# A change to a kernel

A Trainium2 kernel in Tile. Each change is traced through the code before it is run; then its result is given, and at the end why.

## The inputs

From the reference program:

~~~python
D_MODEL = 1024
BATCH = 1
SEQ = 512
DEPTH = 1
GRID_W = 64
HEAD_DIM = 64
A_HEADS = D_MODEL // (2 * HEAD_DIM)
A_KV_HEADS = A_HEADS // 4
A_WINDOW = 128
A_BLOCK = 128
B_HEADS = D_MODEL // (2 * HEAD_DIM)
B_KH_MAX = 8
B_KW = 16
D_FF = 4 * D_MODEL
EPS = 1e-6
A_WIDTH = A_HEADS * HEAD_DIM
A_KV_WIDTH = A_KV_HEADS * HEAD_DIM
B_WIDTH = B_HEADS * HEAD_DIM
IN_WIDTH = A_WIDTH + 2 * A_KV_WIDTH + 3 * B_WIDTH + 2 * D_MODEL
DEPTH_2 = 2
N_Q_HEADS = 8
N_KV_HEADS = 2
GQA_GROUP = N_Q_HEADS // N_KV_HEADS
ATTN_WIDTH = N_Q_HEADS * HEAD_DIM
KV_WIDTH = N_KV_HEADS * HEAD_DIM
N_CONV_GROUPS = 8
CONV_WIDTH = N_CONV_GROUPS * HEAD_DIM
MIX_WIDTH = ATTN_WIDTH + CONV_WIDTH
CONV_K = 3
WINDOW = 128
BLOCK = 128
D_FF_2 = 2816
NORM_EPS = 1e-6
Q_END = ATTN_WIDTH
K_END = Q_END + KV_WIDTH
V_END = K_END + KV_WIDTH
CB_END = V_END + CONV_WIDTH
CC_END = CB_END + CONV_WIDTH
CH_END = CC_END + CONV_WIDTH
IN_WIDTH_2 = CH_END
_drawn_inputs = setup_inputs
def setup_inputs(seed=0):
    out = dict(first_inputs(seed))
    for name, value in second_inputs(seed + 1).items():
        if name != "x":
            out[name + "_2"] = value
    return out
def setup_inputs(seed=0):
    import zlib
    import numpy as np
    out = dict(_drawn_inputs(seed))
    spreads = {}
    factors = {'norm_mix': 5.75,
     'b_gate': 21.407,
     'sink': 8.0,
     'rpb': 4.143,
     'attn_sink_2': 3.43,
     'norm_mlp': 6.297}
    for name, (base, spread) in spreads.items():
        noise = np.random.default_rng([zlib.crc32(name.encode()), seed]).standard_normal(out[name].shape)
        drawn = base * np.exp(spread * noise) if base else spread * noise
        out[name] = __import__('jax').numpy.asarray(drawn.astype(out[name].dtype))
    for name, factor in factors.items():
        out[name] = (out[name] * factor).astype(out[name].dtype)
    return out
~~~

## The kernel

This version passes the check below. Parts that the changes do not touch are left out, as marked.

~~~python
from contextlib import ExitStack
import numpy as np
import concourse.bass as bass
import concourse.tile as tile
from concourse import mybir
from concourse._compat import with_exitstack
F32 = mybir.dt.float32
F32R = mybir.dt.float32r
AF = mybir.ActivationFunctionType
ALU = mybir.AluOpType
PSUM = bass.MemoryType.PSUM
P = 128
S = 512
H = S // 2
D = 1024
KC = D // P
HD = 64
EPS = 1e-6
BIG = 1.0e30
QS = HD ** -0.5
UNIT = 1024
RAW_BUFS = 5
# ... lines 23 to 28 stand in the diff
VEC = {v: i for i, v in enumerate(VEC_NAMES)}
V_BG = 8 * len(VEC_NAMES)
V_CV = V_BG + 16
V_N = V_CV + 24
PRODUCTS = (1, 2, 6, 7, 5, 4, 3)
# ... lines 34 to 46 left out
    ends = np.cumsum(sizes)
    return [list(range(e - n, e)) for e, n in zip(ends, sizes)]
SLICES1 = cut([4, 4, 6, 6, 6, 6])
SLICES2 = cut([4, 6, 6, 6])
# ... lines 51 to 60 stand in the diff
        places, done = 3 * len(ps), 0
        for i, p in enumerate(ps):
            for j, group in enumerate(((1, 2), (6, 7), (5, 4))):
                steps += [("P", p, k) for k in group]
                upto = len(atoms) * (3 * i + j + 1) // places
                steps += atoms[done:upto]
# ... lines 67 to 75 stand in the diff
def pairs2(ms):
    return list(ms)
def _two_heads(base, c):
    a = np.arange(HD)
# ... lines 80 to 82 left out
def weight_plan():
    rows = np.arange(D)
# ... lines 85 to 87 left out
    def tile_(key, arr, layer, r, c, parts=(0, 1)):
        blocks[key] = (arr, layer, r, [c])
        items.extend((key, p) for p in parts)
    for key in MIX1_HEAD + FILL_AB + GB_ORDER:
        kind = key[0]
        if kind in ("pa", "pb"):
            tile_(key, "w_proj_a" if kind == "pa" else "w_proj_b", 0, attn_rows if kind == "pa" else half, _block(0, key[1]))
        elif kind == "qa":
            tile_(key, "w_in", 0, rows, _two_heads(0, key[1]))
# ... lines 97 to 103 stand in the diff
            if step[0] in ("P", "R"):
                key = (name,) + step[:2]
                blocks[key] = (None, layer, rows, ups(step[1]))
                items.append((key, step[2]))
            elif step[0] == "D":
                key = (name, "D", step[1], step[2])
                blocks[key] = (down, layer, np.concatenate([_block(0, k) for k in slices[step[1]]]), [_block(0, step[2])])
                items.append((key, step[3]))
    ffn("mlp", SLICES1, pairs1, lambda m: [("w_up", _block(0, m)), ("w_up", _block(0, m + 1))], "w_down", 0)
    for l in range(2):
        for f in ("ffn1", "ffn2"):
            ffn((l, f), SLICES2, pairs2, lambda m, f=f: [(f"{f}_wg_2", _block(0, m)), (f"{f}_wu_2", _block(0, m))],
                f"{f}_wd_2", l)
            if f == "ffn2":
                break
            for key in MIX2_HEAD + FILL_C:
# ... lines 120 to 126 stand in the diff
        if key in where:
            continue
        arr, layer, r, cols = blocks[key]
        if arr is None:
            where[key] = [(len(units), 0), (len(units) + 1, 0)]
            units += [[(name, layer, r, c)] for name, c in cols]
        else:
            w = len(r)
            last = units[-1] if units else None
            if last and not pair_unit(last, blocks) and sum(len(b[2]) for b in last) + w <= UNIT:
                where[key] = [(len(units) - 1, sum(len(b[2]) for b in last))]
# ... lines 138 to 150 left out
def mask_b():
    out = np.zeros((P, 2, 48), np.float32)
    for v, i in enumerate((0, 3)):
# ... lines 154 to 158 left out
    return out.reshape(P, 2 * 48)
@with_exitstack
def two_blocks(ctx, tc, plan, xT, wstream, vecs, sinks, rpb_g, dists, masks, outT):
    nc = tc.nc
    items, blocks, units, where = plan
    cst = ctx.enter_context(tc.tile_pool(name="cst", bufs=1))
    raw_p = ctx.enter_context(tc.tile_pool(name="raw", bufs=RAW_BUFS))
    wt_p = ctx.enter_context(tc.tile_pool(name="wt", bufs=RING))
    ft_p = ctx.enter_context(tc.tile_pool(name="ft", bufs=5))
    at_p = ctx.enter_context(tc.tile_pool(name="at", bufs=3))
    sm_p = ctx.enter_context(tc.tile_pool(name="sm", bufs=3))
    acc_p = ctx.enter_context(tc.tile_pool(name="acc", bufs=3, space=PSUM))
    y_p = ctx.enter_context(tc.tile_pool(name="yp", bufs=1, space=PSUM))
    sp_p = ctx.enter_context(tc.tile_pool(name="sp", bufs=2, space=PSUM))
    ctx.enter_context(tc.manual_schedule())
    xt = cst.tile([P, KC, S], F32, name="xt")
    x = [xt[:, n, :] for n in range(KC)]
    slot = [cst.tile([P, S], F32R, name=f"r{n}") for n in range(50)]
    pth = cst.tile([P, 768], F32R, name="pth")
    ptl = cst.tile([P, 768], F32R, name="ptl")
    slot += [pth[:, :S], ptl[:, :S]]
    inv = cst.tile([P, S], F32, name="inv")
    inv2 = cst.tile([P, S], F32, name="inv2")
    vec = cst.tile([P, V_N], F32, name="vec")
    ident = cst.tile([P, P], F32, name="ident")
    ones = cst.tile([P, P], F32, name="ones")
    onec = cst.tile([P, 1], F32, name="onec")
    dummy = cst.tile([P, 1], F32, name="dummy")
    epst = cst.tile([P, 1], F32, name="epst")
    dst = cst.tile([P, 640], F32, name="dst")
    msk = cst.tile([P, 2, 48, 1], F32, name="msk")
    snk = cst.tile([P, 3, 8], F32, name="snk")
    nsnk = cst.tile([P, 3, 8], F32, name="nsnk")
    hbg = cst.tile([P, 16], F32, name="hbg")
    gfg = cst.tile([P, KC], F32, name="gfg")
    sqa = inv
    free = list(range(16, 52))
    def take(n, late=False):
        ids = [i for i in free if i >= 28] if late else list(free)
        got = ids[:n]
        assert len(got) == n, "no free slot"
        for i in got:
            free.remove(i)
        return got
    def give(ids):
        free.extend(ids)
        free.sort()
    def pair_of(ids):
        return slot[ids[0]], slot[ids[1]]
    xh = [slot[2 * n] for n in range(KC)]
    xl = [slot[2 * n + 1] for n in range(KC)]
    xop = list(zip(xh, xl))
    xs = []
    for i in range(4):
        s = slot[7 * i:7 * i + 7]
        lo, hi = slice(0, H), slice(H, S)
        xs.append({"b11": (s[0][:, lo], s[1][:, lo]), "t1": (s[0][:, hi], s[1][:, hi]),
                   "b21": (s[2][:, lo], s[3][:, lo]), "b22": (s[2][:, hi], s[3][:, hi]),
                   "t2": (s[4][:, lo], s[5][:, lo]), "t3": (s[4][:, hi], s[5][:, hi]),
                   "t4": (s[6][:, lo], s[6][:, hi]), "slots": s})
    st = {"unit": 0, "split": 0, "next": 0, "off": 0}
    raw, ready, live, sums_of, uses, combined = {}, {}, set(), {}, {}, set()
    for key, _ in items:
        for u, _ in where[key]:
# ... lines 223 to 229 left out
        r = raw_p.tile([P, UNIT], F32, tag="raw", name=f"raw{u}")
# ... lines 231 to 233 left out
        raw[u] = r
# ... lines 235 to 238 left out
    def combine(idx):
# ... lines 240 to 242 left out
        key, part = items[idx]
# ... lines 244 to 252 left out
    def split_item(idx):
        key, part = items[idx]
        combine(idx)
        h = wt_p.tile([P, S], F32R, tag="wh", name=f"wh{idx}")
        lo = wt_p.tile([P, S], F32R, tag="wl", name=f"wl{idx}")
# ... lines 258 to 275 left out
        for u, _ in where[key]:
# ... lines 277 to 286 left out
    def split_to(idx):
        oldest = min(live) if live else st["next"]
        idx = min(idx, oldest + RING - 1, len(items) - 1)
        while st["split"] <= idx:
            split_item(st["split"])
            st["split"] += 1
    def item(key, part, ahead=None):
# ... lines 294 to 299 left out
    def done(idx):
        live.discard(idx)
        ready.pop(idx)
    class hid_of:
        def __init__(self, hid, ms):
            self.hid, self.ms = hid, ms
        def __len__(self):
            return len(self.ms)
        def __getitem__(self, k):
            return pair_of(self.hid[self.ms[k]])
    class Tile:
        def __init__(self, key, opnd, pool=None):
# ... lines 312 to 318 stand in the diff
            for kc in order:
                part = 0 if kc < parts_of(self.key, 0)[1] else 1
                for p in range(part + 1):
                    if p not in self.got:
                        self.fetch(p)
                h, lo = ready[self.got[part]]
                k0, k1 = parts_of(self.key, part)
                c = slice((kc - k0) * P, (kc - k0) * P + P)
                hx, lx = self.opnd[kc]
                self.n += 1
                end = self.n == len(self.opnd)
                nc.tensor.matmul(self.ps, h[:, c], hx, start=(self.n == 1), stop=False)
                nc.tensor.matmul(self.ps, h[:, c], lx, start=False, stop=False)
                nc.tensor.matmul(self.ps, lo[:, c], hx, start=False, stop=end)
                self.left[part] -= 1
                if self.left[part] == 0:
                    done(self.got[part])
        def mm_part(self, part):
            k0, k1 = parts_of(self.key, part)
            self.mm(range(k0, k1))
    deferred, evacs, spaced = [], [], []
    def flush():
        todo, deferred[:] = deferred[:], []
        for f in todo:
# ... lines 343 to 354 stand in the diff
        def one():
            held["t"] = Tile(key, opnd)
            held["t"].mm_part(0)
        def two():
# ... lines 359 to 365 stand in the diff
        t0 = Tile(keys[0], opnd)
        t0.mm(order[:n_e])
        t1 = Tile(keys[1], opnd)
        t1.mm(order[:n_e])
        if n_e:
            t0.mm(order[n_e:])
            t1.mm(order[n_e:])
        else:
            for t in (t0, t1):
                t.fetch(0)
                t.fetch(1)
            for kc in order:
                t0.mm([kc])
                t1.mm([kc])
        if after:
            second = after()
            t2 = Tile(keys[2], opnd)
            t2.mm(order[:3])
            second()
            evs[0](t0.ps)
            evs[1](t1.ps)
            t2.mm(order[3:])
            evs[2](t2.ps)
        else:
            evs[0](t0.ps)
            evs[1](t1.ps)
    def ft(name):
        return ft_p.tile([P, S], F32, tag="ft", name=name)
    def big(tag, name):
        return at_p.tile([P, 768], F32, tag=tag, name=name)
    def split_act(src, hi, lo):
        nc.scalar.copy(hi, src)
        nc.vector.tensor_tensor(lo, src, hi.bitcast(F32), ALU.subtract)
    def bank(name, wide=False):
        t = sp_p.tile([P, 1024], F32, tag="sp", name=name)
        return t if wide else t[:, :512]
# ... lines 402 to 420 stand in the diff
        add = squares(n, sqa, "a", adder=adder)
        nc.scalar.activation(xh[n], x[n], AF.Copy, scale=g)
# ... lines 423 to 450 stand in the diff
            nc.scalar.activation(s[2], x[n], AF.Copy, scale=g)
            nc.vector.scalar_tensor_tensor(t.rearrange("p (a q) -> p a q", a=2), x[n][:, None, hi].to_broadcast([P, 2, H]), g,
                                           xg.pop(n - 4).rearrange("p (a q) -> p a q", a=2), ALU.mult, ALU.subtract)
            nc.scalar.copy(s[4], t)
            nc.vector.scalar_tensor_tensor(u[:, lo], x[n][:, lo], g, t[:, lo], ALU.mult, ALU.subtract)
            nc.vector.scalar_tensor_tensor(s[3], x[n], g, s[2].bitcast(F32), ALU.mult, ALU.subtract)
            nc.scalar.copy(s[6][:, lo], u[:, lo])
            nc.vector.tensor_tensor(s[5], t, s[4].bitcast(F32), ALU.subtract)
            add = square()
            nc.vector.tensor_tensor(s[6][:, hi], u[:, lo], s[6][:, lo].bitcast(F32), ALU.subtract)
# ... lines 461 to 468 stand in the diff
            for i in range(4):
# ... lines 470 to 475 stand in the diff
        nc.vector.tensor_tensor(dg.rearrange("p (i t) -> p i t", i=4), ident[:, None, :].to_broadcast([P, 4, P]),
                                v4[:, :, None].to_broadcast([P, 4, P]), ALU.mult)
        return dg
    def spread(dg, sp):
        nc.tensor.matmul(sp, ones, dg, start=True, stop=True)
        return sp
    def make_inv(new_bank=bank, copy=True):
        vp = var_of(new_bank("varp"), "a")
        v4 = sm_p.tile([P, 4], F32, tag="v4", name="v4")
        nc.scalar.activation(v4, vp[:, 0:4], AF.Sqrt, bias=epst)
        nc.vector.reciprocal(v4, v4)
        dg = diagonal(v4)
        def second():
            sp = spread(dg, new_bank("spread"))
            if copy:
                nc.scalar.copy(inv, sp)
            return sp
        return second
    def preload(func):
        nc.scalar.activation(dummy, epst, func)
    def vcols(key):
        o = 8 * VEC[key]
        return vec[:, o:o + 8]
    def make_attention(kind, q, k, v, y, bias_of, sink_idx, band):
        def keys(i):
            return [i + b for b in band if 0 <= i + b < 4]
        state = {}
        def qk(s):
# ... lines 504 to 506 left out
            sp = bank(f"s{kind}{s}", True).rearrange("p (g k) -> p g k", g=2)
# ... lines 508 to 531 left out
        def soft(s):
# ... lines 533 to 539 left out
            def rest():
                if sink_idx is not None:
                    nc.vector.tensor_tensor(den[:, 0:2], den[:, 0:2], mx[:, 6:8], ALU.add)
                nc.vector.reciprocal(den[:, 2:4], den[:, 0:2])
                for g in range(2):
                    nc.vector.tensor_scalar(t[:, g, :n], t[:, g, :n], den[:, 2 + g:3 + g], None, ALU.mult)
            return rest
        def tr(s):
            t, mx, n, ks = state[s]
            pp = bank(f"pt{kind}{s}", True)
            pv = pp.rearrange("p (j g q) -> p j g q", g=2, q=P)
            for j in range(len(ks)):
                for g in range(2):
                    nc.tensor.transpose(pv[:, j, g, :], t[:, g, P * j:P * j + P], ident)
            w = 256 * len(ks)
            split_act(pp[:, :w], pth[:, :w], ptl[:, :w])
            state[s] = ks
        def pv_(s):
            c, i = divmod(s, 4)
            ks = state.pop(s)
            if i == 0:
                evacuate()
                flush()
            vh, vl = v(c)
            if i % 2 == 0:
                state["y"] = bank_y(f"y{kind}{s}").rearrange("p (a g q) -> p a g q", a=2, g=2)
            yp = state["y"]
            last = len(ks) - 1
            for jj, j in enumerate(ks):
                blk = slice(P * j, P * j + P)
                pc = slice(256 * jj, 256 * jj + 256)
                out = yp[:, i % 2, :, :].rearrange("p g q -> p (g q)")
                nc.tensor.matmul(out, vh[:, blk], pth[:, pc], start=(jj == 0), stop=False)
                nc.tensor.matmul(out, vh[:, blk], ptl[:, pc], start=False, stop=False)
                nc.tensor.matmul(out, vl[:, blk], pth[:, pc], start=False, stop=(jj == last))
            if i % 2 == 1:
                y(c, i // 2, yp)
        return qk, soft, tr, pv_
    def run_attention(steps, fillers, needs, head=1):
        n = len(steps)
        slots = n + TR_LAG + 1
        hold = [50, 51]
        assert all(i in free for i in hold)
        free[:] = [i for i in free if i not in hold]
        total = sum(f[1] for f in fillers)
        parts, have, cost = [], set(), [0.0]
        queue = list(fillers)
        def fill():
# ... lines 588 to 594 left out
            have.add(key)
        def fill_to(share, slack):
            while (queue or parts) and cost[0] < total * share - slack:
                fill()
        for _ in range(2 * head):
            fill()
        total -= cost[0]
        cost[0] = 0.0
        for s in range(slots):
# ... lines 604 to 617 stand in the diff
                rest = steps[s][1](steps[s][4])
                split_to(st["next"] + 2)
                rest()
            fill_to((s + 1) / slots, 0.05)
        assert not queue and not parts
        evacuate()
        flush()
        give(hold)
    def scaled(ps, name, scale=1.0):
        t = ft(name)
# ... lines 628 to 632 left out
    def scaled_by_columns(ps, name, scale=1.0):
# ... lines 634 to 638 left out
    def ev_split(ids, scale=1.0, turn=scaled):
        def f(ps):
            split_act(turn(ps, "evs", scale), slot[ids[0]], slot[ids[1]])
        return f
    def ev_v(ids, turn=scaled):
        def f(ps):
            t = turn(ps, "evv")
            def to_tokens():
                vp = bank("vtr")
                for j in range(4):
                    nc.tensor.transpose(vp[:, P * j:P * j + P], t[:, P * j:P * j + P], ident)
                split_act(vp, slot[ids[0]], slot[ids[1]])
            deferred.append(to_tokens)
        return f
    def y_plain(ids, frees, when_done=None):
        def f(c, ip, yp):
            if c not in ids:
                ids[c] = take(2, late=True)
            hi, lo = pair_of(ids[c])
            cs = slice(256 * ip, 256 * ip + 256)
            for g in range(2):
                r = slice(HD * g, HD * g + HD)
                src = yp[r, :, g, :]
                nc.scalar.copy(hi[r, cs].rearrange("p (a q) -> p a q", a=2), src)
                nc.vector.tensor_tensor(lo[r, cs].rearrange("p (a q) -> p a q", a=2), src,
                                        hi[r, cs].rearrange("p (a q) -> p a q", a=2).bitcast(F32), ALU.subtract)
            if ip == 1:
                give(frees(c))
                if c == 3 and when_done is not None:
                    when_done.append(True)
        return f
    def ev_res(n, scale, prepare):
        def f(ps):
            nc.vector.scalar_tensor_tensor(x[n], ps, scale, x[n], ALU.mult, ALU.add)
            if prepare:
                prepare(n)
        return f
# ... lines 676 to 683 left out
    for _ in range(RAW_BUFS - 2):
# ... lines 685 to 698 left out
    ar = list(range(KC))
# ... lines 700 to 710 left out
        def f(ps):
            nc.scalar.activation(mg[n], scaled(ps, "evg"), AF.Tanh, scale=0.5, bias=hbg[:, n:n + 1])
        return f
    def ev_pa(n):
        def f(ps):
            nc.vector.scalar_tensor_tensor(mg[n], mg[n], 1.0, ps, ALU.add, ALU.mult)
# ... lines 717 to 719 left out
        def f(ps):
            gbt[n] = t = scaled(ps, f"gb{n}")
            nc.scalar.activation(t, t, AF.Tanh, scale=0.5, bias=hbg[:, 8 + n:9 + n])
        return f
    def fill(key):
        def make():
# ... lines 726 to 732 left out
            ids = take(2)
# ... lines 734 to 740 left out
        def f(c, i):
            if (kind, c) not in bias_cache:
                bt = big("bias", f"al{kind}{c}").rearrange("p (g k) -> p g k", g=2)
                for g in range(2):
                    nc.vector.tensor_scalar(bt[:, g, :w], dst[:, d0:d0 + w], -(2.0 ** -(c + 4 * g + 1)), None, ALU.mult)
                bias_cache[(kind, c)] = bt
            bt = bias_cache[(kind, c)]
            return bt[:, :, P:] if i == 0 else bt
# ... lines 749 to 755 left out
    def rpb_bias(c, i):
# ... lines 757 to 760 left out
        lo, hi = (P, 384) if i == 0 else (0, 256) if i == 3 else (0, 384)
# ... lines 762 to 783 left out
    give([i for c in range(4) for i in ya[c]])
    mo = [take(2, late=True) for _ in range(KC)]
    def ev_pb(n):
        def f(ps):
            t = gbt.pop(n)
            nc.vector.scalar_tensor_tensor(
                t.rearrange("p (r c) -> p r c", r=8), t.rearrange("p (r c) -> p r c", r=8), 1.0,
                ps.rearrange("p (c r) -> p r c", r=8), ALU.add, ALU.mult)
            nc.vector.tensor_tensor(t, mg[n], t, ALU.add)
            nc.gpsimd.dma_start(x[n], xv[:, n, :])
            split_act(t, slot[mo[n][0]], slot[mo[n][1]])
        return f
    for key in GB_ORDER:
        if key[0] == "gb":
            linear(key, xop, ev_gb(key[1]))
# ... lines 799 to 816 stand in the diff
            key = (name, "P", m)
            if p == 1:
                held[m] = {"X": acc_p.tile([P, S], F32, tag="acc", name=f"X{m}"), "g": ft(f"g{m}"), "u": ft(f"u{m}")}
            d = held[m]
            if p in (2, 7):
                d["YZ"] = bank(f"YZ{m}")[:, :H]
            out = d["YZ"] if p in (2, 7, 4) else d["X"][:, :H]
            idx = item(key, p, 0)
            h, l = ready[idx]
            for k in range(4):
                hx, lx = xs[k][A_OF[p]]
                c = slice(P * k, P * k + P)
                first = k == 0 and p in (1, 2, 7)
# ... lines 830 to 841 left out
            elif p == 7:
                nc.scalar.copy(u[:, hi], out)
            elif p == 5:
                nc.scalar.copy(g[:, hi], out)
                nc.vector.tensor_tensor(u[:, hi], u[:, hi], g[:, hi], ALU.add)
            elif p == 4:
                nc.vector.tensor_tensor(u[:, lo], out, u[:, lo], ALU.add)
            else:
                later.extend(finish(m, g, u, out, hid))
                held.pop(m)
# ... lines 852 to 859 stand in the diff
                s = xs[k]["slots"][2 * (j // 2):]
                c = slice(P * k, P * k + P)
                first, skip = j < 2 and k == 0, j >= 2
                nc.tensor.matmul(ps, h[:, c], s[0], start=first, stop=False, skip_group_check=skip)
                nc.tensor.matmul(ps, h[:, c], s[1], start=False, stop=False, skip_group_check=skip)
                nc.tensor.matmul(ps, l[:, c], s[0], start=False, stop=(k == 3), skip_group_check=skip)
            done(idx)
# ... lines 867 to 915 stand in the diff
        nc.vector.scalar_tensor_tensor(g[:, lo], g[:, lo], 0.0, inv[:, lo], ALU.max, ALU.mult)
        nc.vector.scalar_tensor_tensor(u, u, 0.0, inv, ALU.max, ALU.mult)
        nc.scalar.activation(g, g, AF.Square)
        nc.scalar.activation(u, u, AF.Square)
        def split(k, t):
            hid[k] = take(2, late=True)
            split_act(t, *pair_of(hid[k]))
        return [lambda: split(m, g), lambda: split(m + 1, u)]
    def finish_silu(m, g, u, c12, hid):
        lo, hi = slice(0, H), slice(H, S)
        nc.vector.tensor_tensor(g[:, hi], c12, inv[:, hi], ALU.mult)
        nc.vector.tensor_tensor(g[:, lo], g[:, lo], inv[:, lo], ALU.mult)
        nc.vector.tensor_tensor(u, u, inv, ALU.mult)
        def split():
            hid[m] = take(2, late=True)
# ... lines 931 to 938 stand in the diff
        f4 = sm_p.tile([P, 4], F32, tag="f4", name="f4")
        nc.vector.tensor_scalar(v4, vp[:, 4:8], EPS, EPS, ALU.add, ALU.mult)
        nc.vector.tensor_tensor(v4, v4, vp[:, 0:4], ALU.add)
# ... lines 942 to 944 left out
        nc.scalar.activation(f4, vp[:, 4:8], AF.Sqrt, bias=epst)
        def second():
            nc.scalar.copy(inv, spread(dg, bank_y("spread")))
            nc.vector.reciprocal(f4, f4)
            dg2 = diagonal(f4)
            def residual():
                invf = big("bias", "invf")[:, :S]
                nc.scalar.copy(invf, spread(dg2, bank_y("invf")))
                def times(n):
                    return lambda: nc.vector.scalar_tensor_tensor(x[n], x[n], gf[:, n:n + 1], invf, ALU.mult, ALU.mult)
# ... lines 955 to 961 stand in the diff
        cs = [take(2, late=True) for _ in range(4)]
        nc.vector.tensor_tensor(inv2, inv, inv, ALU.mult)
        def tap(j, c):
            o = V_CV + 12 * l + 4 * j + c
            return vec[:, o:o + 1]
        def ev_conv(kind, c):
            def f(ps):
                if kind == "cc":
                    tmp["cc"] = u = ft("cc")
                    nc.vector.tensor_tensor(u, ps, inv2, ALU.mult)
                elif kind == "ch":
                    u = tmp["cc"]
                    nc.vector.tensor_tensor(u, u, ps, ALU.mult)
                    tmp["y"] = yv = ft("cy")
                    nc.scalar.activation(yv, u, AF.Copy, scale=tap(2, c))
                    nc.vector.scalar_tensor_tensor(yv[:, 1:], u[:, :S - 1], tap(1, c), yv[:, 1:], ALU.mult, ALU.add)
                    nc.vector.scalar_tensor_tensor(yv[:, 2:], u[:, :S - 2], tap(0, c), yv[:, 2:], ALU.mult, ALU.add)
                else:
                    b = scaled(ps, "cb")
                    nc.vector.tensor_tensor(b, b, tmp["y"], ALU.mult)
                    split_act(b, *pair_of(cs[c]))
            return f
        def fl(key):
            def make():
                if key[0] == "q":
                    qs[key[1]] = take(2)
# ... lines 988 to 990 left out
        f_c = make_attention(f"c{l}", ids_pair(qs), lambda c: pair_of(ks), lambda c: pair_of(vs),
                             y_plain(ys, lambda c: qs[c] + (ks + vs if c == 3 else [])),
                             alibi(f"c{l}", 384, 256), 1 + l, (-1, 0))
        run_attention([(*f_c, s) for s in range(16)], [fl(k) for k in FILL_C],
# ... lines 995 to 1010 stand in the diff
        (nc.sync if n % 2 else nc.scalar).dma_start(outT[P * n:P * n + P, :], x[n])
    assert st["next"] == len(items)
def kernel(**inputs):
# ... lines 1014 to 1059 left out
~~~

## The check

Each version is built for the chip and then run in the instruction-level simulator with its race detector on. The run must end, and the outputs must be finite and agree with the reference within bounds. A version can fail by a data race, a semaphore race, a deadlock, NaN or inf, wrong values, a read of memory that it has not written, or a refusal by the build. The simulator fills memory that was never written with NaN and refuses most reads of bytes that still belong to an earlier tile. Tile gives a tile its slot at its first write; tiles of one tag take their slots in the order in which the code first writes them, while other ready work may be reordered; a deadlock over slots is found when the kernel is built.

## Change 1, to the kernel above

~~~diff
--- before.py
+++ after.py
@@ -23,6 +23,9 @@
 RING = 7
 AHEAD = 5
 TR_LAG = 2
+NORM = (8, 10)
+ORDER = [0, 1, 4, 2, 5, 3, 6, 7]
+PLAIN = 2
 VEC_NAMES = [("norm_mix", 0), ("norm_mlp", 0), ("norm_final", None),
              ("ffn1_norm_2", 0), ("ffn1_norm_2", 1), ("mix_norm_2", 0), ("mix_norm_2", 1),
              ("ffn2_norm_2", 0), ("ffn2_norm_2", 1), ("final_norm_2", None)]
@@ -51,10 +54,11 @@
 def ffn_order(slices, pairs):
     steps = []
     first = pairs(slices[0])
-    a, b = first[0], first[1]
-    steps += [("R", a, 0), ("R", a, 1), ("R", a, 2), ("norm", 0), ("R", a, 3), ("P", b, 1), ("norm", 1)]
-    steps += [("P", b, k) for k in PRODUCTS[1:]]
-    steps += [("P", p, k) for p in first[2:] for k in PRODUCTS]
+    plain = min(PLAIN, len(first) - 1)
+    todo = [("R", p, j) for p in first[:plain] for j in range(4)]
+    todo += [("P", p, k) for p in first[plain:] for k in PRODUCTS]
+    for i, step in enumerate(todo):
+        steps += [("norm", h) for h in range(2) if NORM[h] == i] + [step]
     for s in range(1, len(slices)):
         ps = pairs(slices[s])
         atoms = [("D", s - 1, n, part) for n in range(KC) for part in range(2)]
@@ -67,9 +71,9 @@
                 done = upto
             steps.append(("P", p, 3))
     s = len(slices) - 1
-    steps += [("D", s, 0, 0), ("D", s, 1, 0)]
-    for n in range(KC):
-        steps += [("D", s, n, 1)] + ([("D", s, n + 2, 0)] if n + 2 < KC else [])
+    steps += [("D", s, n, 0) for n in ORDER[:2]]
+    for i in range(KC):
+        steps += [("D", s, ORDER[i], 1)] + [("D", s, n, 0) for n in ORDER[i + 2:i + 3]]
     return steps
 def pairs1(ms):
     return [ms[i] for i in range(0, len(ms), 2)]
@@ -97,7 +101,7 @@
         else:
             base = {"ka": 512, "va": 640, "qb": 768, "kb": 1280, "vb": 1792, "ga": 2304, "gb": 3328}[kind]
             tile_(key, "w_in", 0, rows, _block(base, key[1] if len(key) > 1 else 0))
-    for n in range(KC):
+    for n in ORDER:
         tile_(("wo", n), "w_out", 0, rows, _block(0, n))
     def ffn(name, slices, pairs, ups, down, layer):
         for step in ffn_order(slices, pairs):
@@ -120,7 +124,7 @@
                 base = {"q": 0, "k": 512, "v": 640, "cb": 768, "cc": 1280, "ch": 1792}[key[0]]
                 tile_((l,) + key, "w_in_2", l, rows, _two_heads(0, key[1]) if key[0] == "q" else
                       _block(base, key[1] if len(key) > 1 else 0))
-            for n in range(KC):
+            for n in ORDER:
                 tile_((l, "wo", n), "w_out_2", l, np.concatenate([attn_rows, 512 + half]), _block(0, n))
     units, where = [], {}
     for key, _ in items:
@@ -312,7 +316,8 @@
             self.key, self.opnd, self.n, self.got = key, opnd, 0, {}
             self.left = [b - a for a, b in (parts_of(key, 0), parts_of(key, 1))]
             pool, tag = pool or (acc_p, "acc")
-            self.ps = pool.tile([P, S], F32, tag=tag, name="_".join(str(k) for k in key).replace("(", "").replace(")", ""))
+            name = "_".join(str(k) for k in key).replace("(", "").replace(")", "")
+            self.ps = bank(name) if tag == "sp" else pool.tile([P, S], F32, tag=tag, name=name)
         def fetch(self, part):
             self.got[part] = item(self.key, part)
         def mm(self, order):
@@ -343,12 +348,14 @@
             f()
     def evacuate():
         todo, evacs[:] = evacs[:], []
-        for f in todo:
+        for _, f in todo:
             f()
-    def linear(key, opnd, evac):
-        t = Tile(key, opnd)
+    def linear(key, opnd, evac, pool=None, before=None):
+        t = Tile(key, opnd, pool)
         t.mm(range(len(opnd)))
         flush()
+        if before:
+            before()
         evac(t.ps)
     def halves(key, opnd, evac):
         held = {}
@@ -359,7 +366,7 @@
             held["t"].mm_part(1)
             flush()
             evacuate()
-            evacs.append(lambda: evac(held["t"].ps))
+            evacs.append((key, lambda: evac(held["t"].ps)))
         return [one, two]
     def linear2(keys, opnd, evs, order, late, after=None):
         n_e = len(order) - late
@@ -402,19 +409,28 @@
     def bank_y(name):
         return y_p.tile([P, 512], F32, tag="y", name=name)
     sums, xg = {}, {}
-    def squares(n, acc, key, scale=None, adder=None, apart=False, out=None):
-        sq = acc if n == 0 else ft(f"sq{key}{n}")
+    sq_slots, late_sums = [], []
+    def square_slot():
+        sq_slots.extend(take(1, late=True))
+        return slot[sq_slots[-1]].bitcast(F32)
+    def squares(n, acc, key, scale=None, adder=None, apart=KC, alone=False):
+        own = ORDER.index(n) >= apart
+        sq = square_slot() if own else acc if n == 0 else ft(f"sq{key}{n}")
         if scale is None:
             nc.scalar.activation(sq, x[n], AF.Square)
         else:
             nc.scalar.activation(sq, x[n], AF.Square, scale=scale)
+        def total():
+            sums[key] = [acc]
+            if n:
+                (adder or nc.vector).tensor_tensor(acc, acc, sq, ALU.add)
         def add():
-            if n == KC - 1 and apart:
-                sums[key] = (acc, sq)
-                return
-            sums[key] = (acc if out is None else out,)
-            if n:
-                (adder or nc.vector).tensor_tensor(sums[key][0], acc, sq, ALU.add)
+            if own and alone:
+                sums.setdefault(key, []).append(sq)
+            elif own:
+                late_sums.append(total)
+            else:
+                total()
         return add
     def prep(n, gcols, adder=None):
         g = gcols[:, n:n + 1]
@@ -423,28 +439,27 @@
         nc.vector.scalar_tensor_tensor(xl[n], x[n], g, xh[n].bitcast(F32), ALU.mult, ALU.subtract)
         add()
     def prep_last(n, gcols):
-        add = squares(n, sqa, "a", apart=True)
+        add = squares(n, sqa, "a", apart=7, alone=True)
         nc.scalar.activation(x[n], x[n], AF.Copy, scale=gcols[:, n:n + 1])
         add()
     def prep_pairs(n, gcols, second=None):
         g = gcols[:, n:n + 1]
-        d = xs[n % 4]
-        s = d["slots"]
+        s = xs[n % 4]["slots"]
         lo, hi = slice(0, H), slice(H, S)
         def square():
-            return squares(n, sqa, "a", None if second is None else second[:, n:n + 1])
+            return squares(n, sqa, "a", None if second is None else second[:, n:n + 1], apart=4)
         if n < 4:
-            t = big("bias", f"xg{n}")[:, :S] if n < 3 else inv2
-            xg[n] = t
-            u = ft(f"b11_{n}")
-            nc.scalar.activation(u[:, lo], x[n][:, lo], AF.Copy, scale=g)
-            nc.vector.scalar_tensor_tensor(t[:, lo], x[n][:, hi], g, u[:, lo], ALU.mult, ALU.subtract)
-            nc.scalar.copy(s[0][:, lo], u[:, lo])
+            t = big("bias", f"xg{n}")
+            d = t[:, 2 * H:]
+            xg[n] = t[:, :S]
+            nc.scalar.activation(s[0][:, lo], x[n][:, lo], AF.Copy, scale=g)
+            nc.vector.tensor_tensor(d, x[n][:, hi], x[n][:, lo], ALU.subtract)
+            nc.scalar.activation(s[0][:, hi], d, AF.Copy, scale=g)
+            nc.vector.scalar_tensor_tensor(s[1][:, lo], x[n][:, lo], g, s[0][:, lo].bitcast(F32), ALU.mult, ALU.subtract)
+            nc.scalar.activation(t[:, lo], d, AF.Copy, scale=g)
             nc.scalar.activation(t[:, hi], x[n][:, hi], AF.Copy, scale=g)
-            nc.vector.tensor_tensor(s[1][:, lo], u[:, lo], s[0][:, lo].bitcast(F32), ALU.subtract)
-            nc.scalar.copy(s[0][:, hi], t[:, lo])
             add = square()
-            nc.vector.tensor_tensor(s[1][:, hi], t[:, lo], s[0][:, hi].bitcast(F32), ALU.subtract)
+            nc.vector.scalar_tensor_tensor(s[1][:, hi], d, g, s[0][:, hi].bitcast(F32), ALU.mult, ALU.subtract)
         else:
             t = ft(f"t23_{n}")
             u = ft(f"t4_{n}")
@@ -461,8 +476,8 @@
         add()
         if second is not None:
             if n == 0:
-                sums["fp"] = bank_y("sqf")
-            squares(n, sums["fp"], "f", out=ft("sqf") if n == KC - 1 else None)()
+                xg["f"] = square_slot()
+            squares(n, xg["f"], "f", apart=4)()
     def var_of(vp, *keys):
         for m, key in enumerate(keys):
             two = sums.pop(key)
@@ -470,6 +485,9 @@
                 for j, acc in enumerate(two):
                     nc.tensor.matmul(vp[:, 4 * m + i:4 * m + i + 1], acc[:, P * i:P * i + P], onec,
                                      start=(j == 0), stop=(j == len(two) - 1))
+        assert not late_sums
+        give(sq_slots)
+        sq_slots.clear()
         return vp
     def diagonal(v4):
         dg = ft("dg")
@@ -604,14 +622,14 @@
             if s < n:
                 while not set(needs(s)) <= have:
                     fill()
-                if needs(s):
+                if any(key[-len(k):] == k for k in needs(s) for key, _ in evacs):
                     evacuate()
                 steps[s][0](steps[s][4])
             evacuate()
+            fill_to((s + 0.5) / slots, 0.45)
             if s > TR_LAG:
                 k = s - TR_LAG - 1
                 steps[k][3](steps[k][4])
-            fill_to((s + 0.5) / slots, 0.45)
             if TR_LAG <= s < n + TR_LAG:
                 steps[s - TR_LAG][2](steps[s - TR_LAG][4])
             if s < n:
@@ -799,18 +817,15 @@
         else:
             linear(key, ybop, ev_pb(key[1]))
     give([i for c in range(4) for i in yb[c]])
-    def out_linear(prefix, op, order, scale, prepare):
-        keys = [prefix + ("wo", n) for n in range(KC)]
-        linear2(keys[:2], op, [ev_res(0, scale, prepare), ev_res(1, scale, prepare)], order, 1)
-        for n in range(2, KC):
-            linear(keys[n], op, ev_res(n, scale, prepare))
+    LAST_POOL = {ORDER[-2]: (y_p, "y"), ORDER[-1]: (sp_p, "sp")}
+    def out_linear(prefix, op, order, scale, prepare, before):
+        linear2([prefix + ("wo", n) for n in ORDER[:2]], op, [ev_res(n, scale, prepare) for n in ORDER[:2]], order, 1)
+        for n in ORDER[2:]:
+            linear(prefix + ("wo", n), op, ev_res(n, scale, prepare), LAST_POOL.get(n), before if n == ORDER[-1] else None)
         preload(AF.Sqrt)
-    out_linear((), [pair_of(i) for i in mo], ar, 0.5, lambda n: prep_pairs(n, vcols(("norm_mlp", 0))))
-    for i in mo:
-        give(i)
     A_OF = {1: "b11", 2: "b21", 6: "t2", 7: "t3", 5: "t1", 4: "t4", 3: "b22"}
     def feed_forward(name, slices, pairs, start, finish, scale, prepare):
-        held, tiles, hid = {}, {}, {}
+        held, tiles, hid = {"plain": []}, {}, {}
         norm, later = {}, []
         lo, hi = slice(0, H), slice(H, S)
         def product(m, p):
@@ -852,8 +867,13 @@
         def plain(m, j):
             key = (name, "R", m)
             if j == 0:
-                held[m] = [(acc_p.tile([P, S], F32, tag="acc", name=f"R{m}_{i}"), ft(f"r{m}_{i}")) for i in range(2)]
-            ps, t = held[m][j % 2]
+                held[m] = []
+                for i in range(2):
+                    ids = take(1, late=True)
+                    ps = bank(f"R{m}_{i}") if held["plain"] else acc_p.tile([P, S], F32, tag="acc", name=f"R{m}_{i}")
+                    held[m].append((ps, slot[ids[0]].bitcast(F32), ids))
+                held["plain"].append(m)
+            ps, t, _ = held[m][j % 2]
             idx = item(key, j, 0)
             h, l = ready[idx]
             for k in range(4):
@@ -867,49 +887,60 @@
             if j < 2:
                 nc.scalar.copy(t[:, hi], ps[:, lo])
         def plain_end(m):
-            (p0, t0), (p1, t1) = held.pop(m)
+            (p0, t0, i0), (p1, t1, i1) = held.pop(m)
             for ps, t in ((p0, t0), (p1, t1)):
                 nc.vector.tensor_tensor(t[:, hi], ps[:, hi], t[:, hi], ALU.add)
                 nc.scalar.copy(t[:, lo], ps[:, lo])
             later.extend(finish(m, t0, t1, t0[:, hi], hid))
-        def down(s, n, part):
+            later.append(lambda: give(i0 + i1))
+        def down(s, n, part, before):
             assert not spaced
             last = s == len(slices) - 1
-            while part == 1 and not set(slices[s]) <= set(hid):
+            while not set(slices[s] if part else slices[s][:len(slices[s]) // 2]) <= set(hid):
                 later.pop(0)()
             if part == 0:
-                tiles[n] = Tile((name, "D", s, n), hid_of(hid, slices[s]), None if last or n % 2 else (y_p, "y"))
+                pool = (LAST_POOL.get(n) if before else None) if last else None if n % 2 else (y_p, "y")
+                tiles[n] = Tile((name, "D", s, n), hid_of(hid, slices[s]), pool)
             tiles[n].mm_part(part)
             if part == 1:
                 if last and n == 0:
                     preload(AF.Sqrt)
+                if last and n == KC - 1 and before:
+                    before()
                 ev_res(n, scale, prepare if last else None)(tiles.pop(n).ps)
                 if n == KC - 1:
                     for m in slices[s]:
                         give(hid.pop(m))
-        for step in ffn_order(slices, pairs):
-            if step[0] == "P":
-                todo = later[:1]
-                del later[:1]
-                product(*step[1:])
-                for f in todo:
-                    f()
-                split_to(st["next"] - 1 + AHEAD)
-                flush()
-                if spaced:
-                    spaced.pop(0)()
-            elif step[0] == "R":
-                plain(*step[1:])
-                split_to(st["next"] - 1 + AHEAD)
-            elif step[0] == "D":
-                down(*step[1:])
-                if later:
-                    later.pop(0)()
-            elif step[1] == 0:
-                norm["second"] = start()
-            else:
-                norm["second"]()
-                plain_end(pairs(slices[0])[0])
+        def first():
+            plain(pairs(slices[0])[0], 0)
+        def rest(before=None):
+            for step in ffn_order(slices, pairs)[1:]:
+                if step[0] == "P":
+                    todo = later[:1]
+                    del later[:1]
+                    product(*step[1:])
+                    for f in todo:
+                        f()
+                    split_to(st["next"] - 1 + AHEAD)
+                    flush()
+                    if spaced:
+                        spaced.pop(0)()
+                elif step[0] == "R":
+                    plain(*step[1:])
+                    for _ in range(-(-len(late_sums) // (4 - step[2]))) if len(late_sums) else ():
+                        late_sums.pop(0)()
+                    split_to(st["next"] - 1 + AHEAD)
+                elif step[0] == "D":
+                    down(*step[1:], before)
+                    if later:
+                        later.pop(0)()
+                elif step[1] == 0:
+                    norm["second"] = start()
+                else:
+                    norm["second"]()
+                    for m in held["plain"]:
+                        plain_end(m)
+        return first, rest
     def finish_relu(m, g, u, c12, hid):
         lo, hi = slice(0, H), slice(H, S)
         nc.vector.scalar_tensor_tensor(g[:, hi], c12, 0.0, inv[:, hi], ALU.max, ALU.mult)
@@ -931,8 +962,6 @@
             split_act(u, *pair_of(hid[m]))
         return [lambda: nc.scalar.activation(g, g, AF.Silu), lambda: nc.vector.tensor_tensor(u, u, g, ALU.mult), split]
     gf = vcols(("norm_final", None))
-    feed_forward("mlp", SLICES1, pairs1, lambda: make_inv(bank_y), finish_relu, 1.0,
-                 lambda n: prep_pairs(n, gfg, gf))
     def boundary_inv():
         vp = var_of(bank_y("varp"), "a", "f")
         v4 = sm_p.tile([P, 4], F32, tag="v4", name="v4")
@@ -955,7 +984,7 @@
                 spaced.extend(times(n) for n in range(KC))
             deferred.append(residual)
         return second
-    def mix2(l):
+    def mix2(l, before):
         qs, ys, tmp = {0: take(2)}, {}, {}
         ks, vs = take(2), take(2)
         linear2([(l,) + k for k in MIX2_HEAD], xop, [ev_split(qs[0], QS), ev_split(ks), ev_v(vs)], ar, 1, make_inv)
@@ -995,16 +1024,26 @@
                       lambda s: [("q", s // 4)] if s >= 4 else [])
         both = [ys[c] for c in range(4)] + cs
         out_linear((l,), [pair_of(i) for i in both], [4, 5, 6, 7, 0, 1, 2, 3], 1.0,
-                   lambda n: prep_pairs(n, vcols(("ffn2_norm_2", l))))
+                   lambda n: prep_pairs(n, vcols(("ffn2_norm_2", l))), before)
         for i in both:
             give(i)
+    mlp = feed_forward("mlp", SLICES1, pairs1, lambda: make_inv(bank_y), finish_relu, 1.0,
+                       lambda n: prep_pairs(n, gfg, gf))
+    out_linear((), [pair_of(i) for i in mo], ar, 0.5, lambda n: prep_pairs(n, vcols(("norm_mlp", 0))), mlp[0])
+    for i in mo:
+        give(i)
+    rest = mlp[1]
     for l in range(2):
-        feed_forward((l, "ffn1"), SLICES2, pairs2, (lambda: make_inv(bank_y)) if l else boundary_inv, finish_silu, 0.5,
-                     lambda n: prep(n, vcols(("mix_norm_2", l))))
-        mix2(l)
-        feed_forward((l, "ffn2"), SLICES2, pairs2, lambda: make_inv(bank_y), finish_silu, 0.5,
-                     (lambda n: prep_last(n, vcols(("final_norm_2", None)))) if l else
-                     (lambda n: prep_pairs(n, vcols(("ffn1_norm_2", 1)))))
+        ffn1 = feed_forward((l, "ffn1"), SLICES2, pairs2, (lambda: make_inv(bank_y)) if l else boundary_inv, finish_silu,
+                            0.5, lambda n: prep(n, vcols(("mix_norm_2", l))))
+        ffn2 = feed_forward((l, "ffn2"), SLICES2, pairs2, lambda: make_inv(bank_y), finish_silu, 0.5,
+                            (lambda n: prep_last(n, vcols(("final_norm_2", None)))) if l else
+                            (lambda n: prep_pairs(n, vcols(("ffn1_norm_2", 1)))))
+        rest(ffn1[0])
+        ffn1[1]()
+        mix2(l, ffn2[0])
+        rest = ffn2[1]
+    rest()
     last = make_inv(copy=False)()
     for n in range(KC):
         nc.vector.tensor_tensor(x[n], x[n], last, ALU.mult)
~~~

### Trace

1. The hunks, in order.
 - New constants: `NORM = (8, 10)`, `ORDER`, `PLAIN = 2`.
 - `ffn_order`: up to two plain groups first, norms placed by index, last D steps in `ORDER`.
 - `weight_plan`: `wo` keys in `ORDER`.
 - `Tile`: tag "sp" goes through `bank`.
 - `evacuate`, `linear`, `halves`: keyed evacs and a `before` hook.
 - `squares`, `prep_last`, `prep_pairs`, `var_of`: square slots from `slot`, `late_sums`, a fourth `bias` tile instead of `inv2`, no "sqf" bank.
 - `run_attention`: the evacuation ahead of `qk` only where a needed key is pending; `fill_to` before `pv_`.
 - `out_linear`, `plain`, `down`, `feed_forward`, `mix2`: last tiles in `y` and `sp`, first R step hoisted, second plain group in `sp`.

2. Does the item stream still match the weight plan? `rest` walks `ffn_order(...)[1:]` and `first` does element 0, ("R", first pair, 0). It is called from `before()` after the last `t.mm` or `mm_part(1)`, so all earlier items are taken. `wo` and D both follow `ORDER`. The tail gives (0,0),(1,0),(0,1),(4,0),(1,1),(2,0) and so on to (7,0),(6,1),(7,1): 16 steps, each n twice. The order agrees.

3. Who writes what the hoisted R step reads? `plain(…, 0)` reads `xs[k]["slots"][0]` and `[1]`, written by `prep_pairs` for n = 0..3. In `ORDER` these come at positions 0, 1, 3 and 5; the hook runs at n = 7, position 7. Preps 4..7 write `s[2]` to `s[6]` only. Written in time.

4. Does the new `prep_pairs` keep the values? With `d = x_hi - x_lo`, `s[0]` lo is g·x_lo rounded, `s[0]` hi is g·d rounded, `s[1]` holds both remainders, `t` lo is g·d and `t` hi is g·x_hi. The old code held the same quantities. `t[:, 2 * H:]` is columns 512..767, exactly 256 wide. Operands are SBUF on ACT and DVE.

5. Do four `bias` tiles fit in three bufs? The fourth, n = 3, comes at position 5. Position 2 (n = 4) has already done `xg.pop(0)` and read it. Likewise 5, 6 and 7 follow 1, 2 and 3. A slot is free.

6. Are the sums complete? For `apart=4`, n = 5, 3, 6, 7 get own slots and append `total`. Four entries pop as 2, 1, 1 over j = 1, 2, 3; eight pop as 3, 3, 2. Norm 0 stands at index 8, after these, so `assert not late_sums` holds. `prep_last` leaves `[acc, sq]`, both summed by `var_of`. For "f", n = 0 writes its accumulator first.

7. Can `take` run out of late slots (28..51, 24)? `mo` 16 + squares 4 + first plain 2 = 22. At the mlp end, `hid` 12 + squares 5 + 4 + plain 2 = 23. In `mix2`, 16 + 4 + 2 = 22. Two six-column slices together hold at most 22, and by then the plain slots were given back, since that lambda stands early in the FIFO `later`. Enough each time.

8. `hid` before use: `down` pops `later` until the first half for part 0, all for part 1. In mlp slice 0, `split0` runs at index 10, `split1` at the next P1, and the first D follows P2. Present. Which columns part 0 covers is left out; the new guard only adds waiting where the old had none.

9. Attention: `pv_` still precedes the next `tr`, so `pth` and `ptl` are not overwritten early. The suffix test matches `(l, "q", c)` against `("q", c)`, so a pending query is evacuated before `qk`. The moved fillers use `acc`, with `sp` only for transposes.

10. PSUM: acc 3 banks, y 1, sp 2 × 2, eight in all. `wo` 6 and 7 use y and sp, leaving acc for R's two tiles; earlier acc tiles have been evacuated by then.

11. Is there a cycle over `sp` in the SLICES2 networks? `plain` is 2 there, so R steps are indices 0..7. The second group takes both `sp` slots. Index 8 is P1 (X in the third acc), index 9 is P2, which takes `bank(f"YZ{m}")`. Norm 1, whose branch calls `plain_end`, comes only before index 10. So P2's first write has no free `sp` slot in code order, and the slot's readers are written after it.

12. What do those readers need? `plain_end` reads `ps` and `t`, not YZ. Ahead of its `nc.scalar.copy` stands the copy of `inv`, needing the spread matmul from `dg` and the y bank. Neither depends on P2. If every engine keeps code order, TensorE stops at P2, the spread behind it never runs, ScalarE waits, and the build reports a cycle. If ready work may pass, the spread goes ahead, `plain_end` frees both slots and P2 follows. The tag order of `sp` is kept, as R's tiles were written first. `dg2`, the next `ft` tile, is not needed by `plain_end`.

13. What decides between them? Slots are given at first write and ready work may be reordered, which opens the way out. `tc.manual_schedule()` may pin the order; its rule is not printed. In mlp only one plain group exists, so no `sp` slot is held there.

14. Remaining: the eight `spaced` residuals run within the sixteen P steps after norm 1 and before any D, satisfying `assert not spaced`. The lambdas over `l` run inside their own iteration. `inv` as accumulator is written only after every `finish` has read it.

15. Weighing: values, slots, item order and sums close. The one live risk is YZ at index 9 against both held `sp` slots, a deadlock if the order is strict. The line that closes it otherwise is `norm["second"]()` followed by `plain_end(m)`, both independent of P2. The forecast is a pass, with deadlock the clear alternative.

Verdict before the run: it passes the check (chance of passing: 57 in 100).

### Result

The version deadlocked.

~~~text
DeadlockException: Deadlock detected!
Tile YZ2_7525 (needed by I-7526, InstMatmult from kernel.py::846) is waiting for a slot of tag 'sp' of pool 'sp' (bufs=2); all of that tag's slots are held by R1_0_7411, R1_1_7412.
Tile raw137_7720 (needed by I-7721, InstDMACopy from kernel.py::237) is waiting for a slot of tag 'raw' of pool 'raw' (bufs=5); all of that tag's slots are held by raw132_7281, raw133_7389, raw134_7391, raw135_7543, raw136_7545.
If the tiles on a line above must be live at the same time, raise bufs= for their tag or give some of them another tag.
  line 1095, in kernel: with tile.TileContext(nc) as tc:
~~~

## Trying a fix

Step 11 found it: `YZ2` of P2, index 9, waits for tag `sp`, held by `R1_0` and `R1_1`, whose readers follow norm 1 at index 10. The `raw137` line likely follows from that stall. `NORM` must place `plain_end` before P2.

~~~diff
--- before.py
+++ after.py
@@ -24,5 +24,5 @@
 AHEAD = 5
 TR_LAG = 2
-NORM = (8, 10)
+NORM = (8, 9)
 ORDER = [0, 1, 4, 2, 5, 3, 6, 7]
 PLAIN = 2
~~~

Norm 1 now precedes P2, so the spread and both `plain_end` calls come before `YZ2`, and `sp` is freed in code order. P1 needs only the third `acc` bank. The `ft` order stays dg, g, dg2, u, four of five. Entries of `later` pop one step sooner, gives included. In mlp norm 1 moves before P4, still ahead of `finish`. The remaining risk is a later fault that the deadlock hid. Chance of passing: 82 in 100.

The patched version was refused by the build.

~~~text
DOES NOT COMPILE: [INTERNAL_ERROR] [NCC_INLA001] Unhandled exception with message: === BIR verification failed ===
Reason: Instruction output is consumed by FP32r matmult I-598 but is not rounded to FP32r
Instruction: I-7345
Opcode: Activation
Instruction Source: (Activation: I-7345)Source Kernel "kernel:"File "kernel.py",line 420
Output index: 0
Argument AP:
Access Pattern: [[768,128],[1,512]]
Offset: 0
Memory Location: {pth_135}@SB<0,135296>(128x3072)#Internal DebugInfo: <pth_135||[128, 768]>
[cut]
~~~

### A second try, on top of the first

The run shows the first fault gone: no slot deadlock is reported, and a fault it hid now shows. I-7345, at line 420, is the Square in `squares`. Through `square_slot` it writes plain F32 into `pth`, slot 50. FP32r matmul I-598 reads that location, and since 598 comes before 7345 the refusal seems to go by location, not order. The message is cut, so other writers may follow. `bitcast(F32)` on `slot` set it off; `plain` makes the same slip. Rounding would cost the accumulators precision, so F32 memory is needed. `inv2`, freed by the change, can hold "f". Two late squares fit the three `bias` slots: `xg` 0 and 1 are read by n = 6, `xg` 2 by n = 7. The first plain group fits `ft`, the second `bias`.

~~~diff
--- before.py
+++ after.py
@@ -410,8 +410,7 @@
         return y_p.tile([P, 512], F32, tag="y", name=name)
     sums, xg = {}, {}
-    sq_slots, late_sums = [], []
+    late_sums = []
     def square_slot():
-        sq_slots.extend(take(1, late=True))
-        return slot[sq_slots[-1]].bitcast(F32)
+        return big("bias", "sqs")[:, :S]
     def squares(n, acc, key, scale=None, adder=None, apart=KC, alone=False):
         own = ORDER.index(n) >= apart
@@ -448,5 +447,5 @@
         lo, hi = slice(0, H), slice(H, S)
         def square():
-            return squares(n, sqa, "a", None if second is None else second[:, n:n + 1], apart=4)
+            return squares(n, sqa, "a", None if second is None else second[:, n:n + 1], apart=6)
         if n < 4:
             t = big("bias", f"xg{n}")
@@ -476,7 +475,5 @@
         add()
         if second is not None:
-            if n == 0:
-                xg["f"] = square_slot()
-            squares(n, xg["f"], "f", apart=4)()
+            squares(n, inv2, "f")()
     def var_of(vp, *keys):
         for m, key in enumerate(keys):
@@ -487,6 +484,4 @@
                                      start=(j == 0), stop=(j == len(two) - 1))
         assert not late_sums
-        give(sq_slots)
-        sq_slots.clear()
         return vp
     def diagonal(v4):
@@ -870,9 +865,9 @@
                 held[m] = []
                 for i in range(2):
-                    ids = take(1, late=True)
                     ps = bank(f"R{m}_{i}") if held["plain"] else acc_p.tile([P, S], F32, tag="acc", name=f"R{m}_{i}")
-                    held[m].append((ps, slot[ids[0]].bitcast(F32), ids))
+                    t = big("bias", f"r{m}_{i}")[:, :S] if held["plain"] else ft(f"r{m}_{i}")
+                    held[m].append((ps, t))
                 held["plain"].append(m)
-            ps, t, _ = held[m][j % 2]
+            ps, t = held[m][j % 2]
             idx = item(key, j, 0)
             h, l = ready[idx]
@@ -888,10 +883,9 @@
                 nc.scalar.copy(t[:, hi], ps[:, lo])
         def plain_end(m):
-            (p0, t0, i0), (p1, t1, i1) = held.pop(m)
+            (p0, t0), (p1, t1) = held.pop(m)
             for ps, t in ((p0, t0), (p1, t1)):
                 nc.vector.tensor_tensor(t[:, hi], ps[:, hi], t[:, hi], ALU.add)
                 nc.scalar.copy(t[:, lo], ps[:, lo])
             later.extend(finish(m, t0, t1, t0[:, hi], hid))
-            later.append(lambda: give(i0 + i1))
         def down(s, n, part, before):
             assert not spaced
~~~

No printed line then writes plain F32 into `slot`. Two late sums are popped at j = 1 and 2, before the second group takes two `bias` slots; `invf` takes the third. In `ft`, r0, r1, dg, g and dg2 make five, and u follows the spread that frees dg. No pool grows. The risks are an `ft` or `bias` holder in a left-out line, and an unrounded writer not printed. The counts favour a pass. Chance of passing: 77 in 100.

The patched version passed the check.

The pass confirms that the build now accepts the order and the rounding; it does not show how the verifier matches writers to matmuls, and the patched version was not run on a chip. The patch cures both faults, but defers two "a" squares instead of four and no "f" square. The first try's "`NORM` must place `plain_end` before P2" is too strong: the bank reads could stand in `plain` at j ≥ 2. The `ft` counts guess when `product` first writes g and u, since lines 830 to 841 are left out.

## Why change 1 failed

The deadlock follows from one rule: under `tc.manual_schedule()`, a tile's first write cannot wait for a slot whose release depends on work queued behind that write on the same engine. A second fault was hidden behind it: the build refused plain F32 written to memory that an FP32r matmul reads, although `var_of` reads those squares as F32. So a `slot` tile seen through `bitcast(F32)` is no place for plain F32.

Before the change, the R tiles used `acc`, norm 1 stood ahead of P2, and squares and R results lay in F32 memory.

On a chip. The build stops while the instructions are being ordered, so no program exists and nothing reaches a chip.

The trace in hindsight. Step 13 went wrong. Steps 11 and 12 had the ring, and step 13 then leaned on "ready work may be reordered, which opens the way out"; step 15 counted on it. It was assumed, unchecked, that the spread would be taken ahead of the earlier P2 matmul on TensorE. The printed code pointed the other way: `tc.manual_schedule()` is entered for the whole kernel, and the issue order is laid out by hand with `NORM`, `split_to` and `AHEAD`. A permission to reorder is no promise that a blocked matmul is passed.

The second fault was missed altogether. Steps 6 and 7 follow the squares into `slot` and count its late slots, but ask only whether the sums are complete and a slot is free. The tiles are declared `F32R`, while `square_slot` and `plain` write them through `bitcast(F32)`. The declarations and the writes are both printed. Step 15's "The one live risk" was therefore false: it did not weigh a refusal by the build.

To carry over. When a change makes tiles hold the slots of a tag for longer under `tc.manual_schedule()`, check that what frees a slot does not depend on work queued behind the write that waits for it. A release reachable only through a later instruction on the waiting write's own queue should be counted as a deadlock, not as work the scheduler may pull forward. When a change reuses memory, check the dtype that its other readers demand, not only that it is free.
